# A change to a kernel

A Trainium2 kernel in raw Bass for eight cores. Each change is traced through the code before it is run; then its result is given, and at the end why.

## The inputs

From the reference program:

~~~python
D_MODEL = 4096
BATCH = 4
SEQ = 2048
DEPTH = 1
ATTN_WIDTH = D_MODEL // 2
CONV_WIDTH = D_MODEL - ATTN_WIDTH
MIX_WIDTH = ATTN_WIDTH + CONV_WIDTH
HEAD_DIM = 128
V_HEAD_DIM = 2 * HEAD_DIM
N_DIFF_HEADS = ATTN_WIDTH // V_HEAD_DIM
CONV_GROUP = 128
N_CONV_GROUPS = CONV_WIDTH // CONV_GROUP
CONV_TAPS = 31
ROPE_THETA = 500000.0
ROPE_DIM = HEAD_DIM // 4
D_FF = -(-8 * D_MODEL // (3 * 256)) * 256
Q_BLOCK = 128
Q_COLS = N_DIFF_HEADS * 2 * HEAD_DIM
K_COLS = N_DIFF_HEADS * 2 * HEAD_DIM
V_COLS = N_DIFF_HEADS * V_HEAD_DIM
GLU_COLS = 2 * CONV_WIDTH
N_IN = Q_COLS + K_COLS + V_COLS + GLU_COLS
DEEPNORM_ALPHA = (2 * DEPTH) ** 0.25
DEEPNORM_BETA = (8 * DEPTH) ** -0.25
LN_EPS = 1e-5
MAX_POS_OFFSET = 1024
kernel_name = 'hybrid_diffattn_conformer_deepnorm'
def setup_inputs(seed: int = 0) -> dict:
    key = jax.random.key(seed)
    ks = jax.random.split(key, 24)
    f32 = jnp.float32
    L, D, F = DEPTH, D_MODEL, D_FF
    def nrm(k, shape, scale):
        return jax.random.normal(k, shape, f32) * scale
    x = nrm(ks[0], (BATCH, SEQ, D), 1.0)
    offset = jax.random.randint(ks[1], (BATCH, 1), 0, MAX_POS_OFFSET, dtype=jnp.int32)
    positions = offset + jnp.arange(SEQ, dtype=jnp.int32)[None, :]
    w_in = nrm(ks[2], (L, D, N_IN), D ** -0.5)
    b_glu = nrm(ks[3], (L, GLU_COLS), 0.02)
    conv_w = nrm(ks[4], (L, CONV_TAPS, CONV_WIDTH), CONV_TAPS ** -0.5)
    conv_b = nrm(ks[5], (L, CONV_WIDTH), 0.02)
    conv_ln_g = 1.0 + nrm(ks[6], (L, CONV_WIDTH), 0.02)
    conv_ln_b = nrm(ks[7], (L, CONV_WIDTH), 0.02)
    lam_q1 = nrm(ks[8], (L, HEAD_DIM), 0.1)
    lam_k1 = nrm(ks[9], (L, HEAD_DIM), 0.1)
    lam_q2 = nrm(ks[10], (L, HEAD_DIM), 0.1)
    lam_k2 = nrm(ks[11], (L, HEAD_DIM), 0.1)
    subln_g = 1.0 + nrm(ks[12], (L, V_HEAD_DIM), 0.02)
    w_o = nrm(ks[13], (L, MIX_WIDTH, D), MIX_WIDTH ** -0.5 * DEEPNORM_BETA)
    ln1_g = 1.0 + nrm(ks[14], (L, D), 0.02)
    ln1_b = nrm(ks[15], (L, D), 0.02)
    w_gate = nrm(ks[16], (L, D, F), D ** -0.5)
    w_up = nrm(ks[17], (L, D, F), D ** -0.5)
    w_down = nrm(ks[18], (L, F, D), F ** -0.5 * DEEPNORM_BETA)
    ln2_g = 1.0 + nrm(ks[19], (L, D), 0.02)
    ln2_b = nrm(ks[20], (L, D), 0.02)
    return {'x': x, 'positions': positions, 'w_in': w_in, 'b_glu': b_glu,
            'conv_w': conv_w, 'conv_b': conv_b, 'conv_ln_g': conv_ln_g, 'conv_ln_b': conv_ln_b,
            'lam_q1': lam_q1, 'lam_k1': lam_k1, 'lam_q2': lam_q2, 'lam_k2': lam_k2,
            'subln_g': subln_g, 'w_o': w_o, 'ln1_g': ln1_g, 'ln1_b': ln1_b,
            'w_gate': w_gate, 'w_up': w_up, 'w_down': w_down, 'ln2_g': ln2_g, 'ln2_b': ln2_b}
~~~

## The kernel

This version passes the check below. Parts that the changes do not touch are left out, as marked.

~~~python
import itertools
import math
import numpy as np
import concourse.bass as bass
import concourse.mybir as mybir
from concourse.bass_utils import run_bass_kernel_spmd
F32 = mybir.dt.float32
BF16 = mybir.dt.bfloat16
I32 = mybir.dt.int32
AF = mybir.ActivationFunctionType
ALU = mybir.AluOpType
AX = mybir.AxisListType
D = 4096
S = 2048
B = 4
TA = 1088
TB = S - TA
# ... lines 18 to 24 stand in the diff
SM_SCALE = 128.0 ** -0.5
NEG = -1.0e30
W_Q = 0
W_K = 16
W_V = 32
W_A = 48
W_G = 64
W_O = 80
# ... lines 33 to 39 stand in the diff
C_CLNG = C_CONVB + 16
C_CLNB = C_CLNG + 16
C_LN1G = C_CLNB + 16
C_LN1B = C_LN1G + 32
C_LN2G = C_LN1B + 32
C_LN2B = C_LN2G + 32
C_INVF = C_LN2B + 32
# ... lines 47 to 52 left out
class Buf:
    __slots__ = ("name", "writer", "readers", "sem", "cnt", "tw", "tr", "we")
    def __init__(self, name):
        self.name = name
        self.writer = None
        self.readers = []
# ... lines 59 to 63 left out
class SemPool:
# ... lines 65 to 70 left out
    def get(self):
        if self.i == len(self.sems):
            self.sems.append(self.nc.alloc_semaphore(name=f"s{self.i}"))
        s = self.sems[self.i]
        self.i += 1
        return s
COMPUTE = ("pe", "act", "dve", "pool")
class Prog:
    def __init__(self, nc, pool):
# ... lines 80 to 83 left out
        self.esem = {e: pool.get() for e in COMPUTE}
        self.ecnt = {e: 0 for e in COMPUTE}
        self.waited = {e: {} for e in self.eng}
# ... lines 87 to 89 left out
        self.dq = {}
        self.nid = 0
    def buf(self, name, dma=False):
        b = Buf(f"{name}#{self.nid}")
        self.nid += 1
        if dma:
            b.sem = self.sempool.get()
            self.dmabufs.append(b)
        return b
    def _waits(self, eng, toks):
# ... lines 100 to 104 left out
        for t in toks:
            if t is None:
                continue
            key, sem, val, src = t
# ... lines 109 to 132 left out
    def ready(self, reads, writes, eng="pe"):
# ... lines 134 to 139 left out
    def _time(self, eng, reads, writes, cost):
        t0 = max(self.clock[eng], self.ready(reads, writes, eng))
        t1 = t0 + cost
# ... lines 143 to 149 left out
    def op(self, eng, fn, reads=(), writes=(), cost=0.2):
        toks = self._deps(reads, writes)
        waits = self._waits(eng, toks)
        self.ecnt[eng] += 1
        tok = ("e_" + eng, self.esem[eng], self.ecnt[eng], eng)
        self.q[eng].append((waits, [fn], (self.esem[eng], 1)))
        self._time(eng, reads, writes, cost)
        self._update(tok, reads, writes)
# ... lines 158 to 166 left out
    def dma(self, queue, fns, reads, writes, owner, nbytes=0, extra=()):
        toks = self._deps(reads, writes) + list(extra)
        waits = self._waits(queue, toks)
        owner.cnt += 16 * len(fns)
        tok = ("d_" + owner.name, owner.sem, owner.cnt, "dma")
        self.q[queue].append((waits, list(fns), (owner.sem, 16)))
        t0 = max(self.clock[queue], self.ready(reads, writes, queue))
        self.clock[queue] = t0 + 0.1 * len(fns)
        if queue == "pool":
# ... lines 176 to 183 stand in the diff
        for b in writes:
            b.tw = t1
            b.tr = 0.0
            b.we = "dma"
        self._update(tok, reads, writes)
    def barrier(self):
        toks = self.snapshot()
        for e in self.eng:
            self.pending[e] = list(toks)
    def fence(self, targets, toks=None):
        toks = self.snapshot() if toks is None else toks
        for e in targets:
            self.pending[e] = self.pending[e] + list(toks)
    def replay(self, name, e):
        for waits, fns, inc in self.q[name]:
            for sem, val in waits:
                e.wait_ge(sem, val)
            for fn in fns:
                ins = fn(e)
                ins.then_inc(inc[0], inc[1])
        for sem, val in self._waits(name, []):
            e.wait_ge(sem, val)
def mmc(n):
    return max(64.0, n / 2.4 + 2.5) * 1e-3
def dvc(n):
    return (150.0 + 1.042 * n) * 1e-3
def acc_(n):
    return (190.0 + 0.834 * n) * 1e-3
class Mem:
# ... lines 213 to 217 left out
    def at(self, name, shape, dt, off):
        n = int(np.prod(shape[1:])) * (2 if dt == BF16 else 4)
        assert off + n <= self.top, (self.tag, name, off, n, self.top)
        return self.nc.alloc_sbuf_tensor_at(self.tag + name, list(shape), dt, offset=off), (off + n + 31) // 32 * 32
    def new(self, name, shape, dt):
        t, self.cur = self.at(name, shape, dt, self.cur)
        return t
def build_variant(nc, P, env, kind):
    tag = "ab"[kind]
    T = TB if kind else TA
    XN = XB0 if kind else TA
    XO = TA - XB0 if kind else 0
    Q0 = TA if kind else 0
    KEYS = S if kind else TA
    G = T // 2
# ... lines 233 to 239 stand in the diff
    IDENT = M.new("ident", [128, 128], BF16)
    MASK = M.new("mask", [128, 128], BF16)
    ONESF = M.new("onesf", [128, 128], F32)
    ONESC = M.new("onesc", [128, 128], BF16)
    G8 = M.new("g8", [128, 256], F32)
    LAMC = M.new("lamc", [128, 2], F32)
    AG1 = M.new("ag1", [128, 32], F32)
    AB1 = M.new("ab1", [128, 32], F32)
    EPSC = M.new("epsc", [128, 1], F32)
    SETb = P.buf("setup")
    KR = [CSTb, SETb]
    SLOT0 = M.cur
    SL = [M.at(f"sl{i}", [128, 4096], BF16, SLOT0 + 8192 * i)[0] for i in range(8)]
    SLh = [[P.buf(f"sl{i}{h}", dma=True) for h in range(2)] for i in range(8)]
# ... lines 254 to 259 stand in the diff
    BKb = [P.buf(f"bk{i}") for i in range(8)]
    class Ring:
        def __init__(self, ids):
            self.ids = list(ids)
            self.i = 0
        def peek(self):
            return self.ids[self.i % len(self.ids)]
        def next(self):
            r = self.ids[self.i % len(self.ids)]
            self.i += 1
            return r
    ringsl = Ring(range(4))
    ringgl = Ring(range(4, 8))
    def slot_half(s, half, widx, src_half=None):
        sh = half if src_half is None else src_half
        P.dma("pool", [lambda e: e.dma_start(out=SL[s][:, half * 2048:(half + 1) * 2048],
                                             in_=wst[widx * 128:(widx + 1) * 128, sh * 2048:(sh + 1) * 2048])],
              reads=[], writes=[SLh[s][half]], owner=SLh[s][half], nbytes=128 * 8192)
    def load_slot(widx, ring=ringsl):
        s = ring.next()
        for half in range(2):
            slot_half(s, half, widx)
        return s
# ... lines 283 to 324 left out
    up = [SLh[i][h] for i in range(4) for h in range(2)]
    def sop(eng, fn, reads=(), writes=(), cost=1.2):
        P.op(eng, fn, reads=[CSTb, TMPb, SCRb] + list(reads), writes=[SCRb, SETb] + up + list(writes), cost=cost)
# ... lines 328 to 376 left out
    class Job:
# ... lines 378 to 383 left out
        def part(self, k0, k1):
# ... lines 385 to 390 left out
            def fn(e):
                for kc in range(k0, k1):
                    ins = e.matmul(bk[0:self.rows, 0:self.n], lhsT=self.lhs(kc), rhs=self.rhs(kc), start=(kc == 0), stop=(kc == 31))
                return ins
            rd = [XTg[g] for g in range(k0 // 4, (k1 + 3) // 4)]
# ... lines 396 to 411 left out
    def splits(n, c0=0):
# ... lines 413 to 439 left out
        co, si = CO[:, x0:x0 + n], SI[:, x0:x0 + n]
# ... lines 441 to 453 left out
    def qk(wbase, o, dram, dlist, chunks, CO, SI, cb, scale, ring, first=None, part=None):
# ... lines 455 to 480 left out
    def vpanel(h, tiles, ring, kmaj=False):
        slots = [load_slot(W_V + 2 * h + k) for k in range(2)]
# ... lines 483 to 529 left out
    def glu(g, slots=None, done=()):
        if slots is None:
            slots = (load_slot(W_A + g, ringgl), load_slot(W_G + g, ringgl))
        for ci, (c0, n) in enumerate(gchunks):
# ... lines 534 to 552 left out
        for _ in range(4):
# ... lines 554 to 557 left out
        for ci, (c0, n) in enumerate(gchunks):
# ... lines 559 to 563 left out
        if sum(2 for _ in js) >= 8:
            break
    for _ in kmajor([j for q in js for j in q[2:]]):
        pass
    for g, ci, jg, ja in js:
        c0, n = gchunks[ci]
        glu_evac(g, c0, n, ja.bank, jg.bank)
    for g in range(2):
        for _ in glu(g, gs[g], pre_done[g]):
# ... lines 573 to 594 left out
        for _ in ogen:
# ... lines 596 to 602 left out
        for _ in glu(g):
            pump()
    ringp1.ids = [0, 1, 5, 6, 7] if kind else [0, 1]
# ... lines 606 to 616 left out
    SQ = [None] * 2
# ... lines 618 to 631 left out
    gview = lambda ap: ap.rearrange("p (c w) -> p c w", c=NCH)
    glslots = [SLh[i][h] for i in range(4, 8) for h in range(2)]
    def conv_ln():
        SB = [[2, 3], [6, 7]] if NCH == 2 else [[2], [4]]
        QB = [4, 5] if NCH == 2 else [3]
# ... lines 637 to 644 left out
            def fn(e):
                for c in range(NCH):
                    e.matmul(BK[sb[c]][:, 0:CW], lhsT=ONESC[:, :], rhs=CV[:, g, c * CW:(c + 1) * CW], start=(g == 0), stop=(g == 15))
                for c in range(NCH):
                    ins = e.matmul(BK[QB[c]][:, 0:CW], lhsT=ONESC[:, :], rhs=SQ[x][:, c * CW:(c + 1) * CW], start=(g == 0), stop=(g == 15))
                return ins
# ... lines 651 to 704 left out
    QTH = [p2.new(f"qth{i}", [128, 2, T], BF16) for i in range(2)]
    KTH = [p2.new(f"kth{i}", [128, 2, KEYS], BF16) for i in range(2)]
    VH = [p2.new(f"vh{i}", [128, NKT, 256], BF16) for i in range(2)]
    MST = [p2.new(f"mst{i}", [128, 2, T], BF16) for i in range(2)]
    ON = [p2.new(f"on{i}", [128, 256], BF16) for i in range(2)]
# ... lines 710 to 712 left out
    PT = [p2.new(f"pt{i}", [128, 4, 128], BF16) for i in range(2)]
# ... lines 714 to 716 left out
    PR_ = [p3.new(f"pr{i}", [128, 512], BF16) for i in range(NP_)]
# ... lines 718 to 729 left out
    BT, BO = 6, 7
# ... lines 731 to 757 left out
    class Step:
# ... lines 759 to 780 left out
                    def fn(e, m=m):
                        ins = e.matmul(BK[bk + m][0:nq, 0:w], lhsT=QTH[x][:, m, self.q0:self.q0 + nq], rhs=KTH[x][:, m, c0:c0 + w],
                                       start=True, stop=not diag)
                        if diag:
                            dw = self.kend - self.dk0
                            off = self.qs - self.dk0
                            ins = e.matmul(BK[bk + m][0:nq, self.dk0 - c0:self.kend - c0], lhsT=IDENT[:, off:off + nq], rhs=MASK[:, 0:dw],
                                           start=False, stop=True)
                        return ins
# ... lines 790 to 846 left out
        def tr(self, ci):
# ... lines 848 to 852 left out
            def emit():
                def fn(e):
                    for j in range(nj):
                        kw = min(128, w - 128 * j)
                        ins = e.matmul(BK[BT][0:kw, j * 128:j * 128 + nq], lhsT=PR_[pr][0:nq, j * 128:j * 128 + kw], rhs=IDENT[0:nq, 0:nq],
                                       start=True, stop=True)
                    return ins
                P.op("pe", fn, reads=rd, writes=wr, cost=nj * 0.081)
            return rd, wr, emit
        def trout(self, ci):
            nq = self.nq
            c0, w = self.chunks[ci]
# ... lines 865 to 869 left out
            src = BK[BT][0:kw, 0:nj * 128].rearrange("p (j q) -> p j q", j=nj)[:, :, 0:nq]
            P.op("act", lambda e: e.activation(out=PT[pt][0:kw, 0:nj, 0:nq], in_=src, func=AF.Copy),
                 reads=[BKb[BT]], writes=[PTb[pt]], cost=acc_(nj * nq))
        def pv(self, ci):
            x, nq = self.x, self.nq
            c0, w = self.chunks[ci]
# ... lines 876 to 879 left out
            rd, wr = [PTb[pt], VHb[x]], [BKb[BO]]
            def emit():
                def fn(e):
                    for j in range(nj):
                        kw = min(128, w - 128 * j)
                        ins = e.matmul(BK[BO][0:nq, 0:256], lhsT=PT[pt][0:kw, j, 0:nq], rhs=VH[x][0:kw, c0 // 128 + j, :],
                                       start=(ci == 0 and j == 0), stop=(lastc and j == nj - 1))
                    return ins
# ... lines 888 to 908 left out
        def ot(self):
            nq, y = self.nq, self.y
            rd, wr = [ONb[y]] + KR, [BKb[BT]]
            def emit():
                def fn(e):
                    for c in range(2):
                        ins = e.matmul(BK[BT][:, c * 128:c * 128 + nq], lhsT=ON[y][0:nq, c * 128:(c + 1) * 128], rhs=IDENT[0:nq, 0:nq],
                                       start=True, stop=True)
                    return ins
                P.op("pe", fn, reads=rd, writes=wr, cost=0.162)
            return rd, wr, emit
        def otout(self):
            nq, y, z = self.nq, self.y, self.h % 2
            src = BK[BT][:, 0:256].rearrange("p (c q) -> p c q", c=2)[:, :, 0:nq]
# ... lines 923 to 930 left out
    def attention():
# ... lines 932 to 941 left out
        while slot < len(work) or comb or trq or pvq or norm or otq or facs:
# ... lines 943 to 994 left out
                if n == 1 and len(comb) <= 4:
                    break
            if fa:
                for f in fa[1][2]:
                    f()
                comb += [(fa[0], c) for c in range(len(fa[0].chunks))]
# ... lines 1001 to 1010 stand in the diff
    xres_src = xto.rearrange("(c p) t -> p c t", p=128)
    def mix_load(half, gi, over=()):
# ... lines 1013 to 1020 stand in the diff
        s = None
        for dc in range(32):
            if dc % 2 == 0:
                s = ringsl.next()
            hh = dc % 2
            slot_half(s, hh, W_O + dc, half)
            if first:
                x = dc % 2
                P.dma("sp", [lambda e, x=x, dc=dc: e.dma_start(out=XR[x][:, :], in_=xres_src[:, dc, XO + tsl.start:XO + tsl.stop])], reads=[], writes=[XRb[x]], owner=XRb[x],
                      nbytes=512 * G)
            banks = [units.next() for _ in range(NCH)] if first else None
            u = None if first else units.next()
# ... lines 1033 to 1044 stand in the diff
                    cs = slice(c * CW, (c + 1) * CW)
                    P.op("dve", lambda e, x=x, cs=cs, out=out, dc=dc: e.scalar_tensor_tensor(out=ACC[:, dc, cs], in0=XR[x][:, cs], scalar=ALPHA, in1=out,
                                                                                      op0=ALU.mult, op1=ALU.add),
                         reads=[XRb[x]] + ob, writes=[ACCb[dc]], cost=dvc(CW))
# ... lines 1049 to 1055 stand in the diff
            self.bufs = [BKb[b] for b in banks]
            self.ap = PS[:, 512 * banks[0]:512 * (banks[-1] + 1)].rearrange("p (c w) -> p c w", c=NCH)[:, :, 0:CW]
        def mm(self, c):
            return BK[self.banks[c]][:, 0:CW]
    class Units:
        def __init__(self, groups):
            self.u = [Unit(g) for g in groups]
            self.i = 0
            self.pin = set()
        def next(self):
            while True:
                k = self.i % len(self.u)
                self.i += 1
                if k not in self.pin:
                    return self.u[k]
    def wo_pre():
        mix_load(1, 0, RTb + STGb + VSTb + [COSPb if kind else COSb])
        yield from wo_half(0, 1, ringp1, XRESP, XRESPb, True)
# ... lines 1074 to 1089 left out
    def weave(gen):
        for ms in gen:
# ... lines 1092 to 1110 left out
            rd, wr, emit = ms
# ... lines 1112 to 1122 left out
    if kind:
        while fill_step():
            pass
        ringp1.ids = list(range(8))
        for _ in vpanel(7, own_v, ringp1, kmaj=True):
            pass
        first = [load_slot(W_K + i) for i in range(4)]
        for _ in load_x(xtp, 1024):
            pass
        for _ in qk(W_K, 0, kts, KD[0], prev_k, COSP, SINP, COSPb, 1.0, ringp1, first):
            pass
        done.add(("pk", 0))
        ringp1.ids = [0, 1]
        fl[0] = itertools.chain(prev_items(), wo_pre())
        nxt[0] = None
    att_fence[0] = P.snapshot()
    P.fence(("act", "dve"), att_fence[0])
# ... lines 1140 to 1311 stand in the diff
    dr = lambda n, s, dt, kind: nc.dram_tensor(n, s, dt, kind=kind).ap()
    env = dict(
        wst=dr("wst", [NSLOT * 128, 4096], F32, "ExternalInput"),
        xto=dr("xto", [D, TA], F32, "ExternalInput"),
        xtp=dr("xtp", [D, XB0], F32, "ExternalInput"),
        posb=dr("posb", [128, S], I32, "ExternalInput"),
        cst=dr("cst", [128, NCST], F32, "ExternalInput"),
        tmp=dr("tmp", [128, NTMP], F32, "ExternalInput"),
        kind=dr("kind", [1, 16], I32, "ExternalInput"),
        yt=dr("yt", [D, TA], F32, "ExternalOutput"),
        qts=dr("qts", [2, 1024, TA], BF16, "Internal"),
# ... lines 1323 to 1328 stand in the diff
    pool = SemPool(nc)
    progs = []
    for kind in range(2):
        pool.rewind()
        P = Prog(nc, pool)
        build_variant(nc, P, env, kind)
        progs.append(P)
    flag = env["kind"]
# ... lines 1337 to 1343 left out
    with nc.Block() as block:
        @block.tensor
        def _(e):
            run(e, "pe")
        @block.scalar
        def _(e):
            run(e, "act")
        @block.vector
        def _(e):
            run(e, "dve")
        @block.gpsimd
        def _(e):
            run(e, "pool")
        @block.sync
        def _(e):
            run(e, "sp")
    return nc
def build_wstream(w_in, w_o, w_gate, w_up, w_down):
    wst = np.empty((NSLOT, 128, 4096), dtype=np.float32)
    def put_x(base, W, col0):
        Pn = W[:, col0:col0 + 256].reshape(32, 128, 256)
        for kq in range(2):
            wst[base + kq] = Pn[kq * 16:(kq + 1) * 16].transpose(1, 0, 2).reshape(128, 4096)
    def put_s(idx, W, cols):
        wst[idx] = W[:, cols].reshape(32, 128, 128).transpose(1, 0, 2).reshape(128, 4096)
# ... lines 1369 to 1376 left out
    for h in range(8):
        put_x(W_V + 2 * h, w_in, 4096 + 256 * h)
    for g in range(16):
        put_s(W_A + g, w_in, slice(6144 + 128 * g, 6144 + 128 * (g + 1)))
        put_s(W_G + g, w_in, slice(8192 + 128 * g, 8192 + 128 * (g + 1)))
    for dc in range(32):
        put_s(W_O + dc, w_o, slice(128 * dc, 128 * (dc + 1)))
# ... lines 1384 to 1390 stand in the diff
def prep_inputs(inp):
    g = lambda n: np.asarray(inp[n][0])
    x = np.asarray(inp["x"], dtype=np.float32)
    pos = np.asarray(inp["positions"]).astype(np.int32)
    wst = build_wstream(g("w_in"), g("w_o"), g("w_gate"), g("w_up"), g("w_down"))
    cst = np.zeros((128, NCST), dtype=np.float32)
    cst[:, C_BGLU:C_BGLU + 32] = col32(g("b_glu"))
    cst[:, C_CONVW:C_CONVW + 496] = g("conv_w").reshape(31, 16, 128).transpose(2, 1, 0).reshape(128, 496)
    for c, n, w in ((C_CONVB, "conv_b", 16), (C_CLNG, "conv_ln_g", 16), (C_CLNB, "conv_ln_b", 16), (C_LN1G, "ln1_g", 32), (C_LN1B, "ln1_b", 32),
                    (C_LN2G, "ln2_g", 32), (C_LN2B, "ln2_b", 32)):
# ... lines 1401 to 1406 left out
    for k, nm in enumerate(("lam_q1", "lam_k1", "lam_q2", "lam_k2")):
# ... lines 1408 to 1433 left out
~~~

## The check

Each version is built for the chip and then run in the instruction-level simulator with its race detector on. The run must end, and the outputs must be finite and agree with the reference within bounds. A version can fail by a data race, a semaphore race, a deadlock, NaN or inf, wrong values, a read of memory that it has not written, or a refusal by the build. The simulator fills memory that was never written with NaN and refuses most reads of bytes that still belong to an earlier tile. The race detector takes semaphore waits and drains, with what follows from them, as order. Queue order serves between TensorE's matmuls and transposes, except in the row-tile case below; on another engine it does not order a compute instruction's write after an earlier compute instruction's read, whatever the distance. It also counts as data races, when nothing orders them, two engines on one PSUM bank and 32-partition quadrant, reads included; two matmuls from different row tiles of one tiling mode into one bank and quadrant; and two Pool instructions in which different Q7 cores both read or both write the same 16 partitions, the cores being counted from each operand's start partition. A wait on an engine's compute instruction covers its earlier compute instructions. Most reads of SBUF or PSUM bytes last written under another tensor's name are refused, padding included.

## Change 1, to the kernel above

~~~diff
--- before.py
+++ after.py
@@ -18,7 +18,10 @@
 XB0 = 1024
 DFF = 11008
 NFB = DFF // 128
-FBG = 4
+KS = 4
+KL = 14
+NS = (NFB - KL) // KS
+NP1 = 7
 ALPHA = 2.0 ** 0.25
 LAMBDA_INIT = 0.8 - 0.6 * math.exp(0.0)
 EPS = 1e-5
@@ -33,7 +36,8 @@
 W_GT = 112
 W_UP = 112 + NFB
 W_DW = 112 + 2 * NFB
-NSLOT = 112 + 3 * NFB
+W_DL = W_DW + 4 * NS
+NSLOT = W_DL + 16
 C_BGLU = 0
 C_CONVW = C_BGLU + 32
 C_CONVB = C_CONVW + 16 * 31
@@ -176,8 +180,8 @@
             d = max(self.dq.get(queue, 0.0), t0) + nbytes / 315e3
             t1 = d + 2.0
         else:
-            d = max(self.dq.get(queue, 0.0), t0) + nbytes / 150e3
-            t1 = d + 5.0
+            d = max(self.dq.get(queue, 0.0), t0) + nbytes / 200e3
+            t1 = d + 3.0
         self.dq[queue] = d
         for b in reads:
             b.tr = max(b.tr, t1)
@@ -233,7 +237,7 @@
     NCH = 1 if G <= 512 else 2
     CW = G // NCH
     wst, xto, xtp, posb, cst, tmp, yt = (env[k] for k in ("wst", "xto", "xtp", "posb", "cst", "tmp", "yt"))
-    kts, qts, vsd, cvd, mts, PS = (env[k] for k in ("kts", "qts", "vsd", "cvd", "mts", "PS"))
+    kts, qts, vsd, cvd, mts, hsd, rsd, PS = (env[k] for k in ("kts", "qts", "vsd", "cvd", "mts", "hsd", "rsd", "PS"))
     M = Mem(nc, tag, (nc.sbuf_base + 63) // 64 * 64, nc.sbuf_top)
     CST = M.new("cst", [128, NCST], F32)
     CSTb = P.buf("cst", dma=True)
@@ -254,6 +258,7 @@
     XOFF = SLOT0 + 8 * 8192
     XSZ = max(32 * XN * 2, 32 * G * 4)
     ROFF = XOFF + XSZ
+    assert XOFF + 32 * T * 4 <= nc.sbuf_top and 32 * T * 4 <= XSZ + 64 * G * 2 + 8192
     XT, xe = M.at("xt", [128, 32, XN], BF16, XOFF)
     XTg = [P.buf(f"xt{k}", dma=True) for k in range(8)]
     BK = [PS[:, 512 * i:512 * (i + 1)] for i in range(8)]
@@ -1001,10 +1006,10 @@
             if cur and ci == len(st.chunks) - 1:
                 facs = (st, st.factors())
             slot += 1
-    MH, f0 = M.at("mh", [128, 32, G], BF16, ROFF)
+    HB = [M.at(f"hb{i}", [128, 32, G], BF16, ROFF + 64 * G * i)[0] for i in range(2)]
     ACC, _ = M.at("acc", [128, 32, G], F32, XOFF)
-    MHb = [P.buf(f"mh{k}") for k in range(32)]
-    MHd = P.buf("mhd", dma=True)
+    HBb = [[P.buf(f"hb{i}{k}") for k in range(32)] for i in range(2)]
+    MHd = [P.buf("mhd", dma=True) for _ in range(2)]
     ACCb = [P.buf(f"acc{i}") for i in range(32)]
     XRESPb = [P.buf("xresp", dma=True) for _ in range(2)]
     mpos = lambda kc: (kc - 16) % 32
@@ -1013,8 +1018,8 @@
         tsl = slice(gi * G, (gi + 1) * G)
         k0 = 16 * half
         rd = MTC[gi] if half else MTA
-        P.dma("sp", [lambda e, q=q: e.dma_start(out=MH[:, mpos(k0 + 4 * q):mpos(k0 + 4 * q) + 4, :], in_=mts[k0 + 4 * q:k0 + 4 * q + 4, :, tsl].rearrange("c p t -> p c t"))
-                     for q in range(4)], reads=rd, writes=[MHb[mpos(k)] for k in range(k0, k0 + 16)] + list(over), owner=MHd, nbytes=16 * 256 * G)
+        P.dma("sp", [lambda e, q=q: e.dma_start(out=HB[gi][:, mpos(k0 + 4 * q):mpos(k0 + 4 * q) + 4, :], in_=mts[k0 + 4 * q:k0 + 4 * q + 4, :, tsl].rearrange("c p t -> p c t"))
+                     for q in range(4)], reads=rd, writes=[HBb[gi][mpos(k)] for k in range(k0, k0 + 16)] + list(over), owner=MHd[gi], nbytes=16 * 256 * G)
     def wo_half(gi, half, units, XR, XRb, first):
         tsl = slice(gi * G, (gi + 1) * G)
         k0 = 16 * half
@@ -1033,12 +1038,12 @@
             for c in range(NCH):
                 out, ob = (BK[banks[c]][:, 0:CW], [BKb[banks[c]]]) if first else (u.mm(c), u.bufs)
                 for k1 in range(0, 16, 4):
-                    rd = [SLh[s][hh]] + [MHb[mpos(k0 + k)] for k in range(k1, k1 + 4)]
+                    rd = [SLh[s][hh]] + [HBb[gi][mpos(k0 + k)] for k in range(k1, k1 + 4)]
                     yield rd, ob
                     def fn(e, out=out, s=s, hh=hh, k1=k1, c=c):
                         for k in range(k1, k1 + 4):
                             ins = e.matmul(out, lhsT=SL[s][:, hh * 2048 + k * 128:hh * 2048 + (k + 1) * 128],
-                                           rhs=MH[:, mpos(k0 + k), c * CW:(c + 1) * CW], start=(k == 0), stop=(k == 15))
+                                           rhs=HB[gi][:, mpos(k0 + k), c * CW:(c + 1) * CW], start=(k == 0), stop=(k == 15))
                         return ins
                     P.op("pe", fn, reads=rd, writes=ob, cost=4 * mmc(CW))
                 if first:
@@ -1049,7 +1054,7 @@
             if not first:
                 a = gview(ACC[:, dc, :])
                 P.op("dve", lambda e, a=a, u=u: e.tensor_tensor(out=a, in0=a, in1=u.ap, op=ALU.add), reads=[ACCb[dc]] + u.bufs, writes=[ACCb[dc]], cost=dvc(G))
-                ln_accum(dc)
+                ln_accum(dc, ACC[:, dc, :], ACCb[dc])
     class Unit:
         def __init__(self, banks):
             self.banks = banks
@@ -1140,172 +1145,249 @@
     weave(attention())
     while fill_step():
         pass
-    ringsl.ids = list(range(8))
+    ringsl.ids = list(range(5))
     snap3 = P.snapshot()
-    XRES = [None] * 2
-    SQC = [None] * 2
-    OST = [None] * 2
-    HID = [None] * 2
+    S0 = SLOT0 + 5 * 8192
+    GB = (G * 4 + 31) // 32 * 32
+    f0 = S0
+    XRES, AST, SQC = [None] * 2, [None] * 2, [None] * 2
     for i in range(2):
-        HID[i], f0 = M.at(f"hid{i}", [128, FBG, G], BF16, f0)
         XRES[i], f0 = M.at(f"xres{i}", [128, G], F32, f0)
-        SQC[i], f0 = M.at(f"sqc{i}", [128, G], F32, f0)
-        OST[i], f0 = M.at(f"ost{i}", [128, G], F32, f0)
+        AST[i], f0 = M.at(f"ast{i}", [128, G], F32, f0)
     SUMV, f0 = M.at("sumv", [128, G], F32, f0)
     SQV, f0 = M.at("sqv", [128, G], F32, f0)
     LTMP, f0 = M.at("ltmp", [128, G], F32, f0)
-    HIDb = [P.buf("hid") for _ in range(2)]
+    HRB = KS * T * 2
+    HR0 = SLOT0 + 4 * 8192
+    RS0 = HR0 + 2 * HRB
+    E0 = RS0 + 2 * T * 4
+    assert f0 <= E0
+    HID = [None] * 2
+    for i in range(2):
+        SQC[i], E0 = M.at(f"sqc{i}", [128, G], F32, E0)
+        HID[i], E0 = M.at(f"hid{i}", [128, G], BF16, E0)
+    assert E0 <= SLOT0 + 8 * 8192
     XRESb = [P.buf("xres", dma=True) for _ in range(2)]
+    ASTb = [P.buf("ast", dma=True) for _ in range(2)]
     SQCb = [P.buf("sqc") for _ in range(2)]
-    OSTb = [P.buf("ost", dma=True) for _ in range(2)]
+    HIDb = [P.buf("hid", dma=True) for _ in range(2)]
     SUMVb, SQVb, LSTb = P.buf("sumv"), P.buf("sqv"), P.buf("lst")
     P.fence(("act", "dve", "sp", "pool"), snap3)
     UN = Units([[i] for i in range(8)] if NCH == 1 else [[2 * i, 2 * i + 1] for i in range(4)])
     GV = lambda t: gview(t[:, :])
-    def ln_accum(dc):
+    ln = dict(SUMV=SUMV, SQV=SQV, LTMP=LTMP, SQC=SQC, SUMVb=SUMVb, SQVb=SQVb, LSTb=LSTb, SQCb=SQCb)
+    def ln_accum(dc, A, Ab):
         x = dc % 2
+        SU, SV, SC = ln["SUMV"], ln["SQV"], ln["SQC"]
+        SUb, SVb, SCb = ln["SUMVb"], ln["SQVb"], ln["SQCb"]
         if dc == 0:
-            P.op("dve", lambda e: e.tensor_copy(out=SUMV[:, :], in_=ACC[:, 0, :]), reads=[ACCb[0]], writes=[SUMVb], cost=dvc(G / 2))
-            P.op("act", lambda e: e.activation(out=SQV[:, :], in_=ACC[:, 0, :], func=AF.Square), reads=[ACCb[0]], writes=[SQVb], cost=acc_(G))
+            P.op("dve", lambda e: e.tensor_copy(out=SU[:, :], in_=A), reads=[Ab], writes=[SUb], cost=dvc(G / 2))
+            P.op("act", lambda e: e.activation(out=SV[:, :], in_=A, func=AF.Square), reads=[Ab], writes=[SVb], cost=acc_(G))
         else:
-            P.op("dve", lambda e: e.tensor_tensor(out=SUMV[:, :], in0=SUMV[:, :], in1=ACC[:, dc, :], op=ALU.add), reads=[ACCb[dc], SUMVb], writes=[SUMVb], cost=dvc(G))
-            P.op("act", lambda e: e.activation(out=SQC[x][:, :], in_=ACC[:, dc, :], func=AF.Square), reads=[ACCb[dc]], writes=[SQCb[x]], cost=acc_(G))
-            P.op("dve", lambda e: e.tensor_tensor(out=SQV[:, :], in0=SQV[:, :], in1=SQC[x][:, :], op=ALU.add), reads=[SQCb[x], SQVb], writes=[SQVb], cost=dvc(G))
-    def ln_finish(us, uq):
-        P.op("act", lambda e: e.activation(out=GV(LTMP), in_=us.ap, func=AF.Square), reads=us.bufs, writes=[LSTb], cost=acc_(G))
-        P.op("dve", lambda e: e.tensor_tensor(out=GV(LTMP), in0=uq.ap, in1=GV(LTMP), op=ALU.subtract), reads=uq.bufs + [LSTb], writes=[LSTb], cost=dvc(G))
-        P.op("act", lambda e: e.activation(out=LTMP[:, :], in_=LTMP[:, :], func=AF.Sqrt, bias=EPSC[:, 0:1], scale=1.0), reads=[LSTb] + KR, writes=[LSTb], cost=acc_(G) + 1.4)
-        P.op("dve", lambda e: e.reciprocal(out=uq.ap, in_=GV(LTMP)), reads=[LSTb], writes=uq.bufs, cost=6.5e-3 * G)
-    def ln_mm(u, src, rd, start, stop):
+            P.op("dve", lambda e: e.tensor_tensor(out=SU[:, :], in0=SU[:, :], in1=A, op=ALU.add), reads=[Ab, SUb], writes=[SUb], cost=dvc(G))
+            P.op("act", lambda e: e.activation(out=SC[x][:, :], in_=A, func=AF.Square), reads=[Ab], writes=[SCb[x]], cost=acc_(G))
+            P.op("dve", lambda e: e.tensor_tensor(out=SV[:, :], in0=SV[:, :], in1=SC[x][:, :], op=ALU.add), reads=[SCb[x], SVb], writes=[SVb], cost=dvc(G))
+    def ln_mm(u, src, rd):
         def fn(e):
             for c in range(NCH):
-                ins = e.matmul(u.mm(c), lhsT=ONESF[:, :], rhs=src(c), start=start, stop=stop)
+                ins = e.matmul(u.mm(c), lhsT=ONESF[:, :], rhs=src[:, c * CW:(c + 1) * CW], start=True, stop=True)
             return ins
         P.op("pe", fn, reads=rd + KR, writes=u.bufs, cost=4 * mmc(G))
-    def ln_stats_acc():
+    def ln_stats():
         us, uq = UN.next(), UN.next()
-        ln_mm(us, lambda c: SUMV[:, c * CW:(c + 1) * CW], [SUMVb], True, True)
-        ln_mm(uq, lambda c: SQV[:, c * CW:(c + 1) * CW], [SQVb], True, True)
-        ln_finish(us, uq)
+        LT, LTb = ln["LTMP"], ln["LSTb"]
+        ln_mm(us, ln["SUMV"], [ln["SUMVb"]])
+        ln_mm(uq, ln["SQV"], [ln["SQVb"]])
+        P.op("act", lambda e: e.activation(out=GV(LT), in_=us.ap, func=AF.Square), reads=us.bufs, writes=[LTb], cost=acc_(G))
+        P.op("dve", lambda e: e.tensor_tensor(out=GV(LT), in0=uq.ap, in1=GV(LT), op=ALU.subtract), reads=uq.bufs + [LTb], writes=[LTb], cost=dvc(G))
+        P.op("act", lambda e: e.activation(out=LT[:, :], in_=LT[:, :], func=AF.Sqrt, bias=EPSC[:, 0:1], scale=1.0), reads=[LTb] + KR, writes=[LTb], cost=acc_(G) + 1.4)
+        P.op("dve", lambda e: e.reciprocal(out=uq.ap, in_=GV(LT)), reads=[LTb], writes=uq.bufs, cost=6.5e-3 * G)
+        UN.pin = {UN.u.index(us), UN.u.index(uq)}
         return us, uq
-    def ln_stats_mm():
-        us, uq = UN.next(), UN.next()
-        for dc in range(32):
-            x = dc % 2
-            P.op("act", lambda e, dc=dc, x=x: e.activation(out=SQC[x][:, :], in_=ACC[:, dc, :], func=AF.Square), reads=[ACCb[dc]], writes=[SQCb[x]], cost=acc_(G))
-            ln_mm(us, lambda c, dc=dc: ACC[:, dc, c * CW:(c + 1) * CW], [ACCb[dc]], dc == 0, dc == 31)
-            ln_mm(uq, lambda c, x=x: SQC[x][:, c * CW:(c + 1) * CW], [SQCb[x]], dc == 0, dc == 31)
-        ln_finish(us, uq)
-        return us, uq
-    def ln_norm(dc, us, uq):
-        a = gview(ACC[:, dc, :])
-        P.op("dve", lambda e: e.tensor_tensor(out=a, in0=a, in1=us.ap, op=ALU.subtract), reads=[ACCb[dc]] + us.bufs, writes=[ACCb[dc]], cost=dvc(G))
-        P.op("dve", lambda e: e.tensor_tensor(out=a, in0=a, in1=uq.ap, op=ALU.mult), reads=[ACCb[dc]] + uq.bufs, writes=[ACCb[dc]], cost=dvc(G))
-    def c1_chunk(dc, gi):
-        s = load_slot(W_O + dc)
+    def ln_norm(A, Ab, us, uq):
+        a = gview(A)
+        P.op("dve", lambda e: e.tensor_tensor(out=a, in0=a, in1=us.ap, op=ALU.subtract), reads=[Ab] + us.bufs, writes=[Ab], cost=dvc(G))
+        P.op("dve", lambda e: e.tensor_tensor(out=a, in0=a, in1=uq.ap, op=ALU.mult), reads=[Ab] + uq.bufs, writes=[Ab], cost=dvc(G))
+    RSD = [[P.buf("rsd") for _ in range(32)] for _ in range(2)]
+    def ln1_chunk(dc, us, uq, gi):
+        x = dc % 2
+        A = ACC[:, dc, :]
+        ln_norm(A, ACCb[dc], us, uq)
+        P.op("act", lambda e: e.activation(out=HB[gi][:, dc, :], in_=A, func=AF.Identity, scale=CST[:, C_LN1G + dc:C_LN1G + dc + 1],
+                                           bias=CST[:, C_LN1B + dc:C_LN1B + dc + 1]), reads=[ACCb[dc]] + KR, writes=[HBb[gi][dc]], cost=acc_(G) + 0.2)
+        P.op("act", lambda e: e.activation(out=AST[x][:, :], in_=A, func=AF.Identity, scale=AG1[:, dc:dc + 1], bias=AB1[:, dc:dc + 1]),
+             reads=[ACCb[dc]] + KR, writes=[ASTb[x]], cost=acc_(G) + 0.2)
+        P.dma("act", [lambda e: e.dma_start(out=rsd[dc, :, gi * G:(gi + 1) * G], in_=AST[x][:, :])], reads=[ASTb[x]], writes=[RSD[gi][dc]], owner=ASTb[x], nbytes=512 * G)
+    def xres_load(dc, gi):
         x = dc % 2
         t0 = XO + gi * G
         P.dma("sp", [lambda e: e.dma_start(out=XRES[x][:, :], in_=xres_src[:, dc, t0:t0 + G])], reads=[], writes=[XRESb[x]], owner=XRESb[x], nbytes=512 * G)
+    def wo_chunk(dc, gi):
+        s = load_slot(W_O + dc)
+        x = dc % 2
+        if dc == 0:
+            xres_load(0, gi)
+        if dc < 31:
+            xres_load(dc + 1, gi)
         u = UN.next()
         def fn(e):
             for kc in range(32):
                 for c in range(NCH):
-                    ins = e.matmul(u.mm(c), lhsT=SL[s][:, kc * 128:(kc + 1) * 128], rhs=MH[:, mpos(kc), c * CW:(c + 1) * CW], start=(kc == 0), stop=(kc == 31))
+                    ins = e.matmul(u.mm(c), lhsT=SL[s][:, kc * 128:(kc + 1) * 128], rhs=HB[gi][:, mpos(kc), c * CW:(c + 1) * CW], start=(kc == 0), stop=(kc == 31))
             return ins
-        P.op("pe", fn, reads=MHb + SLh[s], writes=u.bufs, cost=32 * NCH * mmc(CW))
+        P.op("pe", fn, reads=HBb[gi] + SLh[s], writes=u.bufs, cost=32 * NCH * mmc(CW))
         P.op("dve", lambda e: e.scalar_tensor_tensor(out=gview(ACC[:, dc, :]), in0=GV(XRES[x]), scalar=ALPHA, in1=u.ap, op0=ALU.mult, op1=ALU.add),
              reads=[XRESb[x]] + u.bufs, writes=[ACCb[dc]], cost=dvc(G))
-        ln_accum(dc)
+        ln_accum(dc, ACC[:, dc, :], ACCb[dc])
+    HSD = [[P.buf("hsd") for _ in range(NFB)] for _ in range(2)]
+    hidi = [0]
+    def GU(fb, groups):
+        sg_, su = load_slot(W_GT + fb), load_slot(W_UP + fb)
+        for gi in groups:
+            ug, uu = UN.next(), UN.next()
+            x = hidi[0] % 2
+            hidi[0] += 1
+            for s, u in ((sg_, ug), (su, uu)):
+                for c in range(NCH):
+                    def fn(e, s=s, u=u, c=c):
+                        for kc in range(32):
+                            ins = e.matmul(u.mm(c), lhsT=SL[s][:, kc * 128:(kc + 1) * 128], rhs=HB[gi][:, kc, c * CW:(c + 1) * CW], start=(kc == 0), stop=(kc == 31))
+                        return ins
+                    P.op("pe", fn, reads=HBb[gi] + SLh[s], writes=u.bufs, cost=32 * mmc(CW))
+            P.op("act", lambda e, x=x, ug=ug: e.activation(out=GV(SQC[x]), in_=ug.ap, func=AF.Silu), reads=ug.bufs, writes=[SQCb[x]], cost=acc_(G))
+            P.op("dve", lambda e, x=x, uu=uu: e.tensor_tensor(out=GV(HID[x]), in0=GV(SQC[x]), in1=uu.ap, op=ALU.mult),
+                 reads=[SQCb[x]] + uu.bufs, writes=[HIDb[x]], cost=dvc(G))
+            P.dma("sp", [lambda e, x=x: e.dma_start(out=hsd[fb, :, gi * G:(gi + 1) * G], in_=HID[x][:, :])], reads=[HIDb[x]], writes=[HSD[gi][fb]], owner=HIDb[x],
+                  nbytes=256 * G)
+    mix_load(0, 0)
+    mix_load(1, 1)
+    mix_load(0, 1)
+    for _ in wo_half(0, 0, UN, XRES, XRESb, False):
+        pass
+    us, uq = ln_stats()
+    for dc in range(32):
+        ln1_chunk(dc, us, uq, 0)
+        wo_chunk(dc, 1)
+    UN.pin = set()
+    ringsl.ids = list(range(4))
+    GU(0, [0])
+    us, uq = ln_stats()
+    for k in range(NP1 - 1):
+        for dc in range(32 * k // (NP1 - 1), 32 * (k + 1) // (NP1 - 1)):
+            ln1_chunk(dc, us, uq, 1)
+        GU(k + 1, [0])
+    UN.pin = set()
+    for fb in range(NP1):
+        GU(fb, [1])
+    NB = 2 * NCH
+    YA, _ = M.at("ya", [128, 32, T], F32, XOFF)
+    YAb = [P.buf(f"ya{i}") for i in range(32)]
+    HR = [M.at(f"hr{i}", [128, KS, T], BF16, HR0 + HRB * i)[0] for i in range(2)]
+    HRb = [P.buf(f"hr{i}", dma=True) for i in range(2)]
+    YD = [P.buf(f"yd{q}", dma=True) for q in range(4)]
+    bview = lambda ap: ap.rearrange("p (c w) -> p c w", c=NB)
+    lnold = SLh[4] + XRESb + ASTb + [SUMVb, SQVb, LSTb]
+    wide = [list(range(i, i + NB)) for i in range(0, 8, NB)]
+    wi = [0]
+    def hid_load(sp):
+        P.dma("sp", [lambda e, fi=fi: e.dma_start(out=HR[sp % 2][:, fi, :], in_=hsd[KS * sp + fi, :, :][:, 0:T]) for fi in range(KS)],
+              reads=[HSD[gi][KS * sp + fi] for gi in range(2) for fi in range(KS)], writes=[HRb[sp % 2]] + (lnold if sp < 2 else []), owner=HRb[sp % 2],
+              nbytes=KS * 256 * T)
+    def res_load(q):
+        d0 = 8 * q
+        old = ACCb if q < 2 else HBb[0] + HBb[1]
+        P.dma("sp", [lambda e: e.dma_start(out=YA[:, d0:d0 + 8, :], in_=rsd[d0:d0 + 8, :, 0:T].rearrange("c p t -> p c t"))],
+              reads=[RSD[gi][dc] for gi in range(2) for dc in range(d0, d0 + 8)], writes=YAb[d0:d0 + 8] + old, owner=YD[q], nbytes=8 * 512 * T)
+    for fb in range(NP1, NFB):
+        GU(fb, [0, 1])
+        if fb == NP1 + 2:
+            res_load(0)
+            res_load(1)
+            hid_load(0)
+            hid_load(1)
+    res_load(2)
+    res_load(3)
+    order = [(sp, q) for h in range(2) for sp in range(2) for q in range(2 * h, 2 * h + 2)] + [(sp, q) for sp in range(2, NS) for q in range(4)]
+    for sp, q in order:
+        for _ in range(1):
+            s = load_slot(W_DW + 4 * sp + q)
+            for dcl in range(8):
+                dc = 8 * q + dcl
+                banks = wide[wi[0] % len(wide)]
+                wi[0] += 1
+                def fn(e, banks=banks, s=s, dcl=dcl, sp=sp):
+                    for c in range(NB):
+                        for fi in range(KS):
+                            ins = e.matmul(BK[banks[c]][:, 0:CW], lhsT=SL[s][:, (dcl * KS + fi) * 128:(dcl * KS + fi + 1) * 128],
+                                           rhs=HR[sp % 2][:, fi, c * CW:(c + 1) * CW], start=(fi == 0), stop=(fi == KS - 1))
+                    return ins
+                P.op("pe", fn, reads=[HRb[sp % 2], SLh[s][dcl // 4]], writes=[BKb[b] for b in banks], cost=KS * NB * mmc(CW))
+                src = PS[:, 512 * banks[0]:512 * (banks[-1] + 1)].rearrange("p (c w) -> p c w", c=NB)[:, :, 0:CW]
+                y = bview(YA[:, dc, :])
+                P.op("dve", lambda e, src=src, y=y: e.tensor_tensor(out=y, in0=y, in1=src, op=ALU.add),
+                     reads=[YAb[dc]] + [BKb[b] for b in banks], writes=[YAb[dc]], cost=dvc(T))
+        if q == 3 and sp + 2 < NS:
+            hid_load(sp + 2)
+    HF0 = [RS0, HR0]
+    HF = [M.at(f"hf{i}", [128, KL, G], BF16, HF0[i])[0] for i in range(2)]
+    assert HF0[0] + KL * G * 2 <= SLOT0 + 8 * 8192 and KL * G * 2 <= 2 * HRB
+    HFb = [P.buf(f"hf{i}", dma=True) for i in range(2)]
+    WP = [M.at(f"wp{i}", [128, KL * 128], BF16, SLOT0 + 4096 * i)[0] for i in range(4)]
+    WPb = [P.buf(f"wp{i}", dma=True) for i in range(4)]
+    e0 = SLOT0 + 2 * 8192
+    T2 = {}
+    for n in ("s", "v", "l", "c0", "c1", "o0", "o1"):
+        T2[n], e0 = M.at("t2" + n, [128, G], F32, e0)
+    assert e0 <= SLOT0 + 4 * 8192
+    OST = [T2["o0"], T2["o1"]] + [M.at(f"os{i}", [128, G], F32, HF0[0] + i * GB)[0] for i in range(6)]
+    assert 6 * GB <= KL * G * 2
+    OSTb = [P.buf("ost", dma=True) for _ in range(8)]
+    s23 = [SLh[i][h] for i in (2, 3) for h in range(2)]
+    ln.update(SUMV=T2["s"], SQV=T2["v"], LTMP=T2["l"], SQC=[T2["c0"], T2["c1"]], SUMVb=P.buf("s2"), SQVb=P.buf("v2"), LSTb=P.buf("l2"),
+              SQCb=[P.buf("c2") for _ in range(2)])
+    for gi in range(2):
+        k0 = KS * NS
+        P.dma("sp", [lambda e, gi=gi: e.dma_start(out=HF[gi][:, 0:KL // 2, :], in_=hsd[k0:k0 + KL // 2, :, gi * G:(gi + 1) * G].rearrange("f p t -> p f t")),
+                     lambda e, gi=gi: e.dma_start(out=HF[gi][:, KL // 2:KL, :], in_=hsd[k0 + KL // 2:k0 + KL, :, gi * G:(gi + 1) * G].rearrange("f p t -> p f t"))],
+              reads=[HSD[gi][fb] for fb in range(k0, NFB)], writes=[HFb[gi]] + (HRb if gi else SQCb + HIDb), owner=HFb[gi], nbytes=KL * 256 * G)
+    P.fence(("dve", "act"), [b.writer for b in s23] + [t for b in s23 for t in b.readers])
     ytv = yt.rearrange("(c p) t -> p c t", p=128)
+    def piece(n):
+        dc, x = n % 32, n % 4
+        P.dma("pool", [lambda e: e.dma_start(out=WP[x][:, :], in_=wst[(W_DL + dc // 2) * 128:(W_DL + dc // 2 + 1) * 128, (dc % 2) * KL * 128:(dc % 2 + 1) * KL * 128])],
+              reads=[], writes=[WPb[x]] + (SLh[0] + SLh[1] if n < 4 else []), owner=WPb[x], nbytes=128 * KL * 512)
     def ln2_chunk(dc, us, uq, gi):
-        x = dc % 2
-        ln_norm(dc, us, uq)
-        P.op("act", lambda e: e.activation(out=OST[x][:, :], in_=ACC[:, dc, :], func=AF.Identity,
-                                           scale=CST[:, C_LN2G + dc:C_LN2G + dc + 1], bias=CST[:, C_LN2B + dc:C_LN2B + dc + 1]),
-             reads=[ACCb[dc]] + KR, writes=[OSTb[x]], cost=acc_(G) + 0.2)
-        P.dma("act", [lambda e: e.dma_start(out=ytv[:, dc, gi * G:(gi + 1) * G], in_=OST[x][:, :])], reads=[OSTb[x]], writes=[], owner=OSTb[x], nbytes=512 * G)
-    def mm32(u, s, c):
-        def fn(e):
-            for kc in range(32):
-                ins = e.matmul(u.mm(c), lhsT=SL[s][:, kc * 128:(kc + 1) * 128], rhs=MH[:, kc, c * CW:(c + 1) * CW], start=(kc == 0), stop=(kc == 31))
+        x = 2 + dc % 6 if gi else dc % 2
+        A = YA[:, dc, gi * G:(gi + 1) * G]
+        ln_norm(A, YAb[dc], us, uq)
+        P.op("act", lambda e: e.activation(out=OST[x][:, :], in_=A, func=AF.Identity, scale=CST[:, C_LN2G + dc:C_LN2G + dc + 1],
+                                           bias=CST[:, C_LN2B + dc:C_LN2B + dc + 1]), reads=[YAb[dc]] + KR, writes=[OSTb[x]] + ([HFb[0]] if gi and dc < 6 else []), cost=acc_(G) + 0.2)
+        P.dma("sp", [lambda e: e.dma_start(out=ytv[:, dc, gi * G:(gi + 1) * G], in_=OST[x][:, :])], reads=[OSTb[x]], writes=[], owner=OSTb[x], nbytes=512 * G)
+    for n in range(4):
+        piece(n)
+    st2 = None
+    for n in range(64):
+        gi, dc, x = n // 32, n % 32, n % 4
+        u = UN.next()
+        def fn(e, u=u, gi=gi, x=x):
+            for c in range(NCH):
+                for fi in range(KL):
+                    ins = e.matmul(u.mm(c), lhsT=WP[x][:, fi * 128:(fi + 1) * 128], rhs=HF[gi][:, fi, c * CW:(c + 1) * CW], start=(fi == 0), stop=(fi == KL - 1))
             return ins
-        P.op("pe", fn, reads=MHb + SLh[s], writes=u.bufs, cost=32 * mmc(CW))
-    for gi in range(2):
-        if gi == 0:
-            mix_load(0, 0)
-            for _ in wo_half(0, 0, UN, XRES, XRESb, False):
-                pass
-        us, uq = ln_stats_acc()
-        for dc in range(32):
-            ln_norm(dc, us, uq)
-            P.op("act", lambda e, dc=dc: e.activation(out=MH[:, dc, :], in_=ACC[:, dc, :], func=AF.Identity,
-                                                      scale=CST[:, C_LN1G + dc:C_LN1G + dc + 1], bias=CST[:, C_LN1B + dc:C_LN1B + dc + 1]),
-                 reads=[ACCb[dc]] + KR, writes=[MHb[dc]], cost=acc_(G) + 0.2)
-            P.op("act", lambda e, dc=dc: e.activation(out=ACC[:, dc, :], in_=ACC[:, dc, :], func=AF.Identity,
-                                                      scale=AG1[:, dc:dc + 1], bias=AB1[:, dc:dc + 1]),
-                 reads=[ACCb[dc]] + KR, writes=[ACCb[dc]], cost=acc_(G) + 0.2)
-        sbs = [list(range(i, min(i + FBG, NFB))) for i in range(0, NFB, FBG)]
-        def hid_out(fb, fi, hx, ug, uu):
-            x = fb % 2
-            P.op("act", lambda e: e.activation(out=GV(SQC[x]), in_=ug.ap, func=AF.Silu), reads=ug.bufs, writes=[SQCb[x]], cost=acc_(G))
-            P.op("dve", lambda e: e.tensor_tensor(out=gview(HID[hx][:, fi, :]), in0=GV(SQC[x]), in1=uu.ap, op=ALU.mult),
-                 reads=[SQCb[x]] + uu.bufs, writes=[HIDb[hx]], cost=dvc(G))
-        def GU(si):
-            hx = si % 2
-            fbs = sbs[si]
-            fi0 = 0
-            if si == 0:
-                ss = [load_slot(w + fb) for fb in fbs[:2] for w in (W_GT, W_UP)]
-                uu = [UN.next() for _ in ss]
-                for kc in range(32):
-                    for s, u in zip(ss, uu):
-                        def fn(e, s=s, u=u, kc=kc):
-                            for c in range(NCH):
-                                ins = e.matmul(u.mm(c), lhsT=SL[s][:, kc * 128:(kc + 1) * 128], rhs=MH[:, kc, c * CW:(c + 1) * CW], start=(kc == 0), stop=(kc == 31))
-                            return ins
-                        P.op("pe", fn, reads=[MHb[kc], SLh[s][kc // 16]], writes=u.bufs, cost=NCH * mmc(CW))
-                for fi, fb in enumerate(fbs[:2]):
-                    hid_out(fb, fi, hx, uu[2 * fi], uu[2 * fi + 1])
-                fi0 = 2
-            for fi, fb in list(enumerate(fbs))[fi0:]:
-                sg_, su = load_slot(W_GT + fb), load_slot(W_UP + fb)
-                ug, uu = UN.next(), UN.next()
-                for s, u in ((sg_, ug), (su, uu)):
-                    for c in range(NCH):
-                        mm32(u, s, c)
-                hid_out(fb, fi, hx, ug, uu)
-        def DOWN(si):
-            hx = si % 2
-            fbs = sbs[si]
-            slots = [load_slot(W_DW + fb) for fb in fbs]
-            for dc in range(32):
-                u = UN.next()
-                def fn(e, u=u, dc=dc):
-                    for c in range(NCH):
-                        for fi in range(len(fbs)):
-                            ins = e.matmul(u.mm(c), lhsT=SL[slots[fi]][:, dc * 128:(dc + 1) * 128], rhs=HID[hx][:, fi, c * CW:(c + 1) * CW],
-                                           start=(fi == 0), stop=(fi == len(fbs) - 1))
-                    return ins
-                P.op("pe", fn, reads=[HIDb[hx]] + [b for s in slots for b in SLh[s]], writes=u.bufs, cost=len(fbs) * NCH * mmc(CW))
-                a = gview(ACC[:, dc, :])
-                P.op("dve", lambda e, a=a, u=u: e.tensor_tensor(out=a, in0=a, in1=u.ap, op=ALU.add), reads=[ACCb[dc]] + u.bufs, writes=[ACCb[dc]], cost=dvc(G))
-        for si in range(len(sbs) + 1):
-            if si < len(sbs):
-                GU(si)
-            if si >= 1:
-                DOWN(si - 1)
-        us, uq = ln_stats_mm()
-        if gi == 0:
-            mix_load(1, 1)
-            mix_load(0, 1)
-            UN.pin = {UN.u.index(us), UN.u.index(uq)}
-            for dc in range(32):
-                ln2_chunk(dc, us, uq, 0)
-                c1_chunk(dc, 1)
-            UN.pin = set()
-        else:
-            for dc in range(32):
-                ln2_chunk(dc, us, uq, 1)
+        P.op("pe", fn, reads=[HFb[gi], WPb[x]], writes=u.bufs, cost=KL * NCH * mmc(CW))
+        if n + 4 < 64:
+            piece(n + 4)
+        if n == 32:
+            st2 = ln_stats()
+        A = YA[:, dc, gi * G:(gi + 1) * G]
+        P.op("dve", lambda e, u=u, A=A: e.tensor_tensor(out=gview(A), in0=gview(A), in1=u.ap, op=ALU.add), reads=[YAb[dc]] + u.bufs, writes=[YAb[dc]], cost=dvc(G))
+        ln_accum(dc, A, YAb[dc])
+        if gi and n >= 33:
+            ln2_chunk(n - 33, st2[0], st2[1], 0)
+    ln2_chunk(31, st2[0], st2[1], 0)
+    us, uq = ln_stats()
+    for dc in range(32):
+        ln2_chunk(dc, us, uq, 1)
     P.barrier()
 def build_program():
     nc = bass.Bass("TRN2", target_bir_lowering=False)
@@ -1323,6 +1405,8 @@
         kts=dr("kts", [2, 1024, S], BF16, "Internal"),
         vsd=dr("vsd", [8, S, 256], BF16, "Internal"),
         cvd=dr("cvd", [16, 128, TA], BF16, "Internal"),
+        hsd=dr("hsd", [NFB, 128, TA], BF16, "Internal"),
+        rsd=dr("rsd", [32, 128, TA], F32, "Internal"),
         mts=dr("mts", [32, 128, TA], BF16, "Internal"),
         PS=nc.alloc_psum_tensor("ps", [128, 4096], F32),
     )
@@ -1384,7 +1468,12 @@
     for fb in range(NFB):
         put_s(W_GT + fb, w_gate, slice(128 * fb, 128 * (fb + 1)))
         put_s(W_UP + fb, w_up, slice(128 * fb, 128 * (fb + 1)))
-        wst[W_DW + fb] = w_down[fb * 128:(fb + 1) * 128, :]
+    for sp in range(NS):
+        part = w_down[sp * KS * 128:(sp + 1) * KS * 128, :].reshape(KS, 128, 4, 8, 128)
+        wst[W_DW + 4 * sp:W_DW + 4 * sp + 4] = part.transpose(2, 1, 3, 0, 4).reshape(4, 128, 4096)
+    part = w_down[NS * KS * 128:, :].reshape(KL, 128, 16, 2, 128)
+    wst[W_DL:W_DL + 16] = 0.0
+    wst[W_DL:W_DL + 16, :, 0:2 * KL * 128] = part.transpose(2, 1, 3, 0, 4).reshape(16, 128, 2 * KL * 128)
     return wst.reshape(NSLOT * 128, 4096)
 def col32(v):
     return np.ascontiguousarray(v.reshape(-1, 128).T)
~~~

### Trace

1. Hunks in order.
 - Constants: FBG goes; KS=4, KL=14, NS=(86−14)/4=18, NP1=7.
 - Weights: W_DL = W_DW+72, NSLOT = W_DL+16.
 - Host timing model: sp/act DMA costs only.
 - env: `hsd`, `rsd` in DRAM.
 - Assert for YA's space.
 - MH becomes HB[0], HB[1] at ROFF+64·G·i; MHd becomes two owners; mix_load, wo_half and ln_accum take the new names.
 - Tail rewritten: five, then four slots; XRES/AST/SUMV/SQV/LTMP above slot 4; GU stores hidden blocks to hsd; LN1 residual goes to rsd; YA over ACC+HB; HR double buffer; last 14 blocks from HF and WP; LN2 with T2 and OST.
 - build_wstream: w_down repacked.

2. Weights. The first 72 blocks are reshaped to (fi,p,q,dcl,c) and transposed to (q,p,dcl,fi,c). The reader takes column (dcl·4+fi)·128, half dcl//4, so dcl=4 starts at 2048. They agree. The tail gives (16,p,2,14,128); `piece` reads row block dc//2 at (dc%2)·1792. That matches too.

3. Space, variant a (T=1088, G=544, NCH=2, CW=272). ACC is 69632 bytes and XSZ is 69632; HB[0] and HB[1] are 34816 each, so they end at XOFF+139264, exactly 32·T·4. The absolute total needs NCST, the SBUF base and top, which are left out. Variant b (T=960, G=480): HB ends at XOFF+126976 and YA at XOFF+122880. Nothing printed shows an overflow.

4. Slot area, variant a, relative to SLOT0. XRES, AST, SUMV, SQV, LTMP: 40960+7·2176=56192. RS0=32768+2·8704=50176, E0=58880, so `assert f0 <= E0` holds. SQC and HID end at 65408 ≤ 65536. HF[0] is 50176+15232=65408. T2 is 16384+15232=31616 ≤ 32768. WP lies within slots 0 and 1.

5. Does HB[1] overwrite attention tiles still being read? `P.fence(("act", "dve", "sp", "pool"), snap3)` precedes the sp loads, so sp waits for the snapshot first. The same fence serves AST, SQC and HID.

6. Group 0, then group 1. wo_half(0,0) fills ACC, and ln_stats pins two units. ln1_chunk(0) reads ACC[0] and wo_chunk(0,1) then rewrites it; both carry ACCb[0]. wo_chunk reads HB[1] while ln1_chunk writes HB[0]. SUMV is restarted after ln_mm, whose read carries SUMVb. With four units, two pinned leave two for GU. These trips are sound.

7. GU calls. GU(0,[0]) through GU(6,[0]), then GU(0..6,[1]), then `GU(fb, [0, 1])` for fb 7..85. Do the deferred functions keep the group? `P.op` appends fn to `self.q`, and only `replay` runs `ins = fn(e)`, inside the Block, after build_variant has returned. Loop variables must therefore be bound at definition.

8. Inside GU, `for gi in groups:` makes gi a local loop variable. The matmul is `def fn(e, s=s, u=u, c=c)` with `rhs=HB[gi][:, kc, ...]`; gi is unbound. The store is `lambda e, x=x: e.dma_start(out=hsd[fb, :, gi * G:(gi + 1) * G], ...)`; gi is unbound there as well. fb is a parameter and safe. For groups [0] or [1] the last value is the right one. For [0,1] both trips see gi=1 at replay.

9. fb=7 by hand in variant a. hidi has reached 14, so trip gi=0 uses x=0 and trip gi=1 uses x=1. At replay both sets of matmuls read HB[1]. Store A sends HID[0] to hsd[7,:,544:1088]; store B sends HID[1] to the same hsd[7,:,544:1088]. Columns 0:544 of block 7 are written by nobody. The same holds through fb=85.

10. Are stores A and B ordered? Dependencies were recorded while gi was live: A writes HSD[0][7], B writes HSD[1][7], different Buf objects, so B does not wait on A. B waits on the dve write of HID[1], which waits on the store of trip 13, not on A. A increments HIDb[0]'s semaphore, next needed by the dve op of trip 16. Both stores are issued from sp, but the Trainium skill's DMA page says two DMAs on one queue are not ordered and only the completion semaphore orders them. So two writes to the same DRAM bytes are unordered.

11. Later consequence. hid_load(1) at fb=9 reads hsd blocks 4..7, columns 0:T; block 7, columns 0:544, was never written. hid_load(2) and HF[0] have the same hole. In the simulator those columns hold NaN. This comes after step 10's pair.

12. Other closures. The down loop binds banks, s, dcl, sp; wi is read at build time. The final fn binds u, gi, x. HF loads bind gi. ln1_chunk, wo_chunk, ln2_chunk and piece take gi, dc or n as parameters. hid_load binds fi. Only GU drops the group.

13. HR over slot 4 and the LN buffers: hid_load(0) and (1) name `lnold`, so sp waits for SUMV, SQV, LTMP, XRES and AST users. HF[0]'s overlap with SQV and LTMP comes later on sp, after those waits, and also names SQCb and HIDb. HF[1] names HRb.

14. Down order: (0,0),(0,1),(1,0),(1,1),(0,2),(0,3); hid_load(2) after (0,3) is after every use of HR[0] for sp=0. A middle step, (9,3), reloads HR[1] with sp=11. (17,3) loads nothing. Banks: variant a alternates 0–3 and 4–7, tracked by BKb.

15. Final phase: T2 is fenced on s23's writer and readers. WP pieces 0..3 name SLh[0], SLh[1]. OST 2..7 lie on HF[0], and chunks dc<6 name HFb[0]. At n=32, ln_stats takes the two units after u, so u is not overwritten. No further fault shows.

16. Ranking. GU's late-bound gi is certain in both variants. Its first effect is the unordered pair of stores to hsd[7], a DRAM data race; the reads of unwritten hsd and NaN follow. The forecast is a data race, with an unwritten read or NaN next if the detector passes over the pair.

Verdict before the run: it fails with a data race (chance of passing: 3 in 100).

### Result

The version failed with a data race.

~~~text
RaceCondition: Single-core race (core 0)
WRITE(hsd) without proper synchronization with prior op WRITE(hsd) that updates s75 to 128, but this WRITE only waited on s75 >= 112. Both are SDMA packets (numbered per (queue, engine) ring, over the whole run, in the order their producers registered them): prior is packets on HWDGE queue of SP (qSPDynamicHW) engines 0,1,2,3,4,5,6,7,8,9,10,11,12,13,14,15 (#321 on engine 0); current is packets on HWDGE queue of SP (qSPDynamicHW) engines 0,1,2,3,4,5,6,7,8,9,10,11,12,13,14,15 (#322 on engine 0): same ring (engine 0), but no packet from #321 up to (not including) #322 carries DMB or WB, and a bit [cut]
Prior Instruction I-113290 :  SP DMACopy out=[dt.bfloat16@hsd_set+975392:[[1088, 128], [1, 544]]] in=[dt.bfloat16@ahid0_146_set:[[544, 128], [1, 544]]] queue=qSPDynamicHW mode=Copy oob_is_err=True cce_op=AluOpType.bypass single_packet=False ant_dge_precooked=True  update:S[s75]+=16
Current Instruction I-113292 :  SP DMACopy out=[dt.bfloat16@hsd_set+975392:[[1088, 128], [1, 544]]] in=[dt.bfloat16@ahid1_148_set:[[544, 128], [1, 544]]] queue=qSPDynamicHW mode=Copy oob_is_err=True cce_op=AluOpType.bypass single_packet=False ant_dge_precooked=True  update:S[s76]+=16
~~~

## Trying a fix

Steps 8 to 10 found this. Offset 975392 is 7·128·1088+544, group 1's columns of hsd block 7, for both stores; s75 and s76 are HIDb[0] and HIDb[1]. GU's matmul and store closures must both keep their own gi. No other printed closure drops it.

~~~diff
--- before.py
+++ after.py
@@ -1250,5 +1250,5 @@
             for s, u in ((sg_, ug), (su, uu)):
                 for c in range(NCH):
-                    def fn(e, s=s, u=u, c=c):
+                    def fn(e, s=s, u=u, c=c, gi=gi):
                         for kc in range(32):
                             ins = e.matmul(u.mm(c), lhsT=SL[s][:, kc * 128:(kc + 1) * 128], rhs=HB[gi][:, kc, c * CW:(c + 1) * CW], start=(kc == 0), stop=(kc == 31))
@@ -1258,5 +1258,5 @@
             P.op("dve", lambda e, x=x, uu=uu: e.tensor_tensor(out=GV(HID[x]), in0=GV(SQC[x]), in1=uu.ap, op=ALU.mult),
                  reads=[SQCb[x]] + uu.bufs, writes=[HIDb[x]], cost=dvc(G))
-            P.dma("sp", [lambda e, x=x: e.dma_start(out=hsd[fb, :, gi * G:(gi + 1) * G], in_=HID[x][:, :])], reads=[HIDb[x]], writes=[HSD[gi][fb]], owner=HIDb[x],
+            P.dma("sp", [lambda e, x=x, gi=gi: e.dma_start(out=hsd[fb, :, gi * G:(gi + 1) * G], in_=HID[x][:, :])], reads=[HIDb[x]], writes=[HSD[gi][fb]], owner=HIDb[x],
                   nbytes=256 * G)
     mix_load(0, 0)
~~~

With gi bound, the two stores of a block name disjoint columns, matching HSD[0] and HSD[1], and each matmul reads the HB half its dependencies name, so every hsd column is written before it is loaded. The patch adds no bytes, waits or instructions. The risk is a fault hidden in the rewritten down phase, the overlays of HF, WP and T2, or a left-out line; the printed overlaps are all named or fenced. Chance of passing: 86 in 100.

The patched version passed the check.

The run confirms that binding `gi` in both closures is enough for the check in both variants; the patched version was not run on a chip. It cures the fault: each store goes to the columns that its `HSD` Buf stands for, and each matmul reads its own half of `HB`. No wait is added and no part of the change is given up. No run tested the two hunks apart. The printed code shows no other place to mend.

## Why change 1 failed

The deciding rule is Python's: a closure looks up a loop variable when it is called, and here the call comes in `replay`, while the Bufs were chosen when the operation was recorded.

Before the change, the hidden blocks stayed in SBUF and the matmuls read the single `MH`, so no closure in the gate and up phase used `gi`. The printed stores that did use it took it as a parameter of `ln2_chunk`.

A chip is harmed. By the code, group-0 columns of `hsd` blocks 7 to 85 are never written yet later loaded. The Trainium skill's DMA page adds that descriptors on one engine's queue may finish writing out of order. The rule that the order a kernel author has between two DMAs is the completion semaphore stands on that page.

The trace in hindsight. The forecast was right. Steps 7 to 10 decided it, and they hold. The body of `run`, and so its call of `replay`, is left out; step 7 rested on it, and the offset bears it out. Step 3 left the absolute SBUF total open; the version reached simulation, so the build accepted it. Step 11's unwritten reads come later on sp and are not in the message; the patched version has neither them nor the fault of both trips reading `HB[1]`.

To carry over. When functions are stored for later replay, check that each one binds every variable it uses that is rebound before the replay, such as the variable of a new inner loop; otherwise an address computed at replay can differ from the one that the recorded dependencies stand for.
